# A change to a kernel

A Trainium2 kernel in Tile. Each change is traced through the code before it is run; then its result is given, and at the end why.

## The inputs

From the reference program:

~~~python
D_MODEL = 1024
BATCH = 1
SEQ = 2048
DEPTH = 1
N_META = 16
D_SSD = D_MODEL
SSD_HEAD_DIM = 64
SSD_HEADS = D_SSD // SSD_HEAD_DIM
SSD_GROUPS = 4
SSD_STATE = 128
SSD_CONV_K = 4
SSD_CHUNK = 128
SSD_CONV_DIM = D_SSD + 2 * SSD_GROUPS * SSD_STATE
GLA_HEADS = 4
GLA_DK = D_MODEL // 2
GLA_DV = D_MODEL
GLA_HEAD_K = GLA_DK // GLA_HEADS
GLA_HEAD_V = GLA_DV // GLA_HEADS
GLA_GATE_RANK = 16
GLA_GATE_TEMP = 16.0
GLA_CHUNK = 64
N_BRANCH = 2
D_BRANCH = D_MODEL
IN_WIDTHS = (
    D_SSD,
    SSD_CONV_DIM,
    SSD_HEADS,
    GLA_DK,
    GLA_DK,
    GLA_DV,
    GLA_DV,
    GLA_GATE_RANK,
    N_BRANCH * D_MODEL,
)
N_IN = sum(IN_WIDTHS)
EPS = 1e-6
kernel_name = "hybrid_ssd_gla_gated_merge"
_drawn_inputs = setup_inputs
def setup_inputs(seed: int = 0) -> dict:
    key = jax.random.key(seed)
    ks = jax.random.split(key, 16)
    f32 = jnp.float32
    nrm = jax.random.normal
    x = nrm(ks[0], (BATCH, SEQ, D_MODEL), f32)
    meta_tokens = nrm(ks[1], (N_META, D_MODEL), f32)
    norm_w = 1.0 + 0.02 * nrm(ks[2], (DEPTH, D_MODEL), f32)
    w_in = nrm(ks[3], (DEPTH, D_MODEL, N_IN), f32) * D_MODEL ** -0.5
    conv_w = nrm(ks[4], (DEPTH, SSD_CONV_K, SSD_CONV_DIM), f32) * SSD_CONV_K ** -0.5
    conv_b = 0.02 * nrm(ks[5], (DEPTH, SSD_CONV_DIM), f32)
    dt_init = jnp.exp(jax.random.uniform(ks[6], (DEPTH, SSD_HEADS), f32,
                                         minval=math.log(1e-3), maxval=math.log(1e-1)))
    dt_bias = dt_init + jnp.log(-jnp.expm1(-dt_init))
    a_log = jnp.log(jax.random.uniform(ks[7], (DEPTH, SSD_HEADS), f32, minval=1.0, maxval=16.0))
    d_skip = 1.0 + 0.1 * nrm(ks[8], (DEPTH, SSD_HEADS), f32)
    ssd_norm_w = 1.0 + 0.02 * nrm(ks[9], (DEPTH, D_SSD), f32)
    gla_gate_w2 = nrm(ks[10], (DEPTH, GLA_GATE_RANK, GLA_DK), f32) * GLA_GATE_RANK ** -0.5
    gla_gate_b = 0.5 * nrm(ks[11], (DEPTH, GLA_DK), f32)
    gla_norm_w = 1.0 + 0.02 * nrm(ks[12], (DEPTH, GLA_HEAD_V), f32)
    w_branch = nrm(ks[13], (DEPTH, N_BRANCH, D_BRANCH, D_MODEL), f32) * D_BRANCH ** -0.5
    w_out = nrm(ks[14], (DEPTH, D_MODEL, D_MODEL), f32) * D_MODEL ** -0.5
    final_norm_w = 1.0 + 0.02 * nrm(ks[15], (D_MODEL,), f32)
    return {"x": x, "meta_tokens": meta_tokens, "norm_w": norm_w, "w_in": w_in,
            "conv_w": conv_w, "conv_b": conv_b, "dt_bias": dt_bias, "a_log": a_log,
            "d_skip": d_skip, "ssd_norm_w": ssd_norm_w, "gla_gate_w2": gla_gate_w2,
            "gla_gate_b": gla_gate_b, "gla_norm_w": gla_norm_w, "w_branch": w_branch,
            "w_out": w_out, "final_norm_w": final_norm_w}
def setup_inputs(seed=0):
    import zlib
    import numpy as np
    out = dict(_drawn_inputs(seed))
    spreads = {}
    factors = {'norm_w': 3.013,
     'conv_b': 19.448,
     'ssd_norm_w': 200.0,
     'gla_norm_w': 106.192,
     'final_norm_w': 23.433,
     'd_skip': 62.073}
    for name, (base, spread) in spreads.items():
        noise = np.random.default_rng([zlib.crc32(name.encode()), seed]).standard_normal(out[name].shape)
        drawn = base * np.exp(spread * noise) if base else spread * noise
        out[name] = __import__('jax').numpy.asarray(drawn.astype(out[name].dtype))
    for name, factor in factors.items():
        out[name] = (out[name] * factor).astype(out[name].dtype)
    return out
~~~

## The kernel

This version passes the check below. Parts that the changes do not touch are left out, as marked.

~~~python
from contextlib import ExitStack
import concourse.bass as bass
import concourse.tile as tile
from concourse import mybir
from concourse._compat import with_exitstack
F32 = mybir.dt.float32
F32R = mybir.dt.float32r
BF16 = mybir.dt.bfloat16
U8 = mybir.dt.uint8
AF = mybir.ActivationFunctionType
ALU = mybir.AluOpType
P = 128
D = 1024
KT = 8
META = 16
BLK = 512
NCH = BLK // P
SG = 4
GH = 4
NH = 16
EPS = 1e-6
NWR = 3
NSQ = 5
NT4 = 5
NACT = 8
NC1 = 8
NAS = 6
LATE_G = 2
LEVELS = (64, 32, 16, 8, 4, 2)
NMSK = len(LEVELS) + 1
QSCALE = 128.0 ** -0.5
ITEMP = 1.0 / 16.0
T_SSD = 0
T_GLA = 16
T_GATE = 32
@with_exitstack
def trunk_kernel(ctx: ExitStack, tc: tile.TileContext, xm, xmt, w_feat, w_tok, w_zm, w_br, w_o,
                 cf32, cmsk, pvec, fnw, hvec, gw2, out):
    nc = tc.nc
    seq = xm.shape[0] - META
    nblk = seq // BLK
    cnt = [0]
    def mk(pool, shape, dt, tag, **kw):
        cnt[0] += 1
        return pool.tile(shape, dt, tag=tag, name=f"{tag}_{cnt[0]}", **kw)
    base = ctx.enter_context(tc.tile_pool(name="base", bufs=1))
    wdram = ctx.enter_context(tc.tile_pool(name="wdram", bufs=1, space=bass.MemoryType.DRAM))
    dpool = ctx.enter_context(tc.tile_pool(name="dpool", bufs=2, space=bass.MemoryType.DRAM))
    mhalf = base.tile([P, 4], F32, name="mhalf")
    nc.vector.memset(mhalf, -0.5)
    def left(name):
        return wdram.tile([P, BLK], F32, tag=name, name=name, bufs=1)
    u_left = [[left(f"u_{b}_{kt}") for kt in range(KT)] for b in range(nblk)]
    y_left = [[[left(f"y{n}_{b}_{kt}") for kt in range(KT)] for b in range(nblk)] for n in range(2)]
    HB = BLK // 2
    UNIT = 2 * BLK
    nsb = seq // UNIT
    def make_sums(pool, tag, nb, braw, sums, j, c, store):
        cs = slice(c * HB, (c + 1) * HB)
        pair = [mk(pool, [P, 512], F32, tag, bufs=nb).rearrange("p (i c) -> p i c", i=2) for _ in range(2)]
        for r, (k, t) in zip((t[:, i] for t in pair for i in range(2)), ((0, 1), (0, 0), (1, 1), (1, 0))):
            nc.sync.dma_start(r, braw(4 * k + j, t)[:, cs])
        yield
        (b12, b11), (b22, b21) = [(t[:, 0], t[:, 1]) for t in pair]
        for o, x, y in ((b11, b12, b11), (b12, b22, b12), (b22, b22, b11), (b21, b21, b22)):
            nc.gpsimd.tensor_tensor(o, x, y, op=ALU.subtract)
        yield
        for dst, src in zip(sums, pair):
            store.dma_start(dst[j][:, :, cs], src)
    def new_sums(name):
        return [[wdram.tile([P, 2, BLK], F32, tag=f"{name}_t{i}_{j}", name=f"{name}_t{i}_{j}", bufs=1)
                 for j in range(4)] for i in range(2)]
    def braw_u(s):
        return lambda k, t: u_left[2 * s + t][k]
    def braw_y(n, s):
        return lambda k, t: y_left[n][2 * s + t][k]
    def braw_o(k, t):
        return w_o[t, :, k * BLK:(k + 1) * BLK]
# ... lines 79 to 82 left out
    late = []
# ... lines 84 to 91 left out
    ueven = ctx.enter_context(tc.tile_pool(name="ueven", bufs=KT))
    inputs = ctx.enter_context(ExitStack())
    spool = inputs.enter_context(tc.tile_pool(name="spool", bufs=2))
    uodd = inputs.enter_context(tc.tile_pool(name="uodd", bufs=KT))
    wpool = inputs.enter_context(tc.tile_pool(name="wpool", bufs=3))
    first = ctx.enter_context(ExitStack())
    def pool1(name, bufs):
        return first.enter_context(tc.tile_pool(name=name, bufs=bufs, side="right"))
    bpool, wk, sm, const = pool1("bpool", 1), pool1("wk", 2), pool1("sm", 4), pool1("const", 1)
    pj = ctx.enter_context(tc.tile_pool(name="pj", bufs=3, space=bass.MemoryType.PSUM))
    pt = ctx.enter_context(tc.tile_pool(name="pt", bufs=3, space=bass.MemoryType.PSUM))
    pc = ctx.enter_context(tc.tile_pool(name="pc", bufs=2, space=bass.MemoryType.PSUM))
    def bank(pool, tag):
        return mk(pool, [P, 512], F32, tag)
    cst = const.tile([P, 4, P], F32, name="cst")
# ... lines 107 to 109 left out
    pv = const.tile([P, 118], F32, name="pv")
# ... lines 111 to 117 left out
    ones_r = const.tile([P, P], F32R, name="ones_r")
# ... lines 119 to 122 left out
    s_ssd = const.tile([P, SG, 256], F32, name="s_ssd")
    s_gla = const.tile([P, GH, 256], F32, name="s_gla")
    tails = const.tile([P, 16, 3], F32, name="tails")
    nc.vector.memset(tails, 0.0)
    kept, unsaved = {}, []
    def load_w(key, src):
# ... lines 129 to 132 left out
        else:
# ... lines 134 to 137 left out
            kept[key] = wdram.tile([P, 2, n], F32, tag="k_" + key, name="k_" + key, bufs=1)
# ... lines 139 to 141 left out
    def load_raw(src):
        raw = mk(wpool, [P, 512], F32, "wr", bufs=NWR)[:, :src.shape[-1]]
        nc.sync.dma_start(raw, src)
        return raw
    def save(n):
        while len(unsaved) > n:
            nc.sync.dma_start(*unsaved.pop(0))
    def accum(ps, stat, mov, first, last, **kw):
        (sh, sl), (mh, ml) = stat, mov
        nc.tensor.matmul(ps, sh, mh, start=first, stop=False, **kw)
        nc.tensor.matmul(ps, sh, ml, start=False, stop=False, **kw)
        nc.tensor.matmul(ps, sl, mh, start=False, stop=last, **kw)
    def proj_feat(key, src, segs, moving):
        pss = [bank(pj, "pj") for _ in segs]
        for half in range(2):
            h, lo = load_w(f"{key}_{half}", src[:, half * 512:(half + 1) * 512])
            for k4 in range(4):
                kt = half * 4 + k4
                cs = slice(k4 * P, (k4 + 1) * P)
                for ps, (a, n) in zip(pss, segs):
                    accum(ps[:, :n], (h[:, cs], lo[:, cs]), moving(kt, a, n), kt == 0, kt == KT - 1)
        return pss
    def proj_tok(key, src, u, starts, banks, width=256, per=2, sub=None):
        nq = KT // per
        opened = set()
# ... lines 167 to 179 left out
    def halves_of(pool, tag):
        bks = [bank(pool, tag) for _ in range(2)]
        return bks, [(i // 2, bks[i // 2][:, i % 2 * 256:(i % 2 + 1) * 256]) for i in range(4)]
    def rstd_of(ssq, n, scale):
        r = mk(sm, [P, 4], F32, "rstd")
        nc.vector.tensor_scalar(r[:, :n], ssq, scale, EPS, op0=ALU.mult, op1=ALU.add)
        nc.gpsimd.tensor_tensor(r[:, :n], r[:, :n], mhalf[:, :n], op=ALU.pow)
        return r
    def split(h, lo, src):
        nc.scalar.activation(h, src, AF.Copy)
        nc.vector.tensor_tensor(lo, src, h.bitcast(F32), op=ALU.subtract)
    def u_tile(b):
        return mk(uodd, [P, 2, BLK], F32R, "uo") if b % 2 else mk(ueven, [P, 2, META + BLK], F32R, "ue")
    def load_u(b):
# ... lines 194 to 196 left out
        u = []
        def rows_load(r0, n, i=None):
            xt = mk(wk, [P, D], F32, "tok4", bufs=NT4) if i is None else mk(spool, [P, META + BLK], F32, "acc")[:, :BLK]
            nc.sync.dma_start(xt[:n], xm[r0:r0 + n, :] if i is None else xm[r0:r0 + n, i * BLK:(i + 1) * BLK])
            return xt
        def rstd_rows(ss, n):
            r = mk(sm, [P, 1], F32, "rs1")
            nc.vector.tensor_scalar(r[:n], ss[:n], 1.0 / D, EPS, op0=ALU.mult, op1=ALU.add)
            nc.gpsimd.tensor_tensor(r[:n], r[:n], mhalf[:n, 0:1], op=ALU.pow)
            return r
        def rows_rstd(r0, n, vector):
            ss = mk(sm, [P, 1], F32, "ss")
            xt = rows_load(r0, n)
            if vector:
                nc.vector.scalar_tensor_tensor(xt[:n], xt[:n], 1.0, xt[:n], op0=ALU.mult, op1=ALU.mult,
                                               accum_out=ss[:n])
            else:
                nc.scalar.activation(xt[:n], xt[:n], AF.Square, accum_out=ss[:n])
            return rstd_rows(ss, n)
# ... lines 216 to 265 left out
    def fetch_u(b):
        next_u[b] = yield from load_u(b)
# ... lines 268 to 270 left out
    hv = const.tile([P, 2, NH], F32, name="hv")
    nc.sync.dma_start(hv, hvec)
    hcw = const.tile([P, 16, 4], F32, name="hcw")
    nc.vector.tensor_scalar(hcw, conv_w, 0.5, None, op0=ALU.mult)
    hcb = const.tile([P, 16], F32, name="hcb")
    nc.vector.tensor_scalar(hcb, conv_b, 0.5, None, op0=ALU.mult)
    hsw = const.tile([P, 8], F32, name="hsw")
    nc.vector.tensor_scalar(hsw, ssd_w, 0.5, None, op0=ALU.mult)
    hgw = const.tile([P, 2], F32, name="hgw")
    nc.vector.tensor_scalar(hgw, gla_w, 0.5, None, op0=ALU.mult)
    nega = const.tile([P, NH], F32, name="nega")
    nc.scalar.activation(nega, hv[:, 1], AF.Exp)
    nc.vector.tensor_scalar(nega, nega, -1.0, None, op0=ALU.mult)
    w2 = const.tile([48, 512], F32R, name="w2")
    msk = const.tile([P, NMSK, P], U8, name="msk")
    def late_constants():
        w2r = mk(wk, [P, META + BLK], F32, "act", bufs=NACT)[:48, :512]
        for i in range(3):
            nc.sync.dma_start(w2r[16 * i:16 * i + 16, :], gw2)
        nc.scalar.activation(w2, w2r, AF.Copy)
        nc.vector.tensor_tensor(w2[32:48], w2r[32:48], w2[32:48].bitcast(F32), op=ALU.subtract)
        mstg = mk(wk, [P, D], F32, "tok4", bufs=NT4)[:, :NMSK * P]
        nc.sync.dma_start(mstg, cmsk)
        nc.vector.tensor_copy(msk.rearrange("p l t -> p (l t)"), mstg)
# ... lines 295 to 317 left out
        def t80(tag):
            return mk(sm, [P, 5, NH], F32, tag, bufs=1)[:, :nck]
# ... lines 320 to 327 left out
        nc.scalar.activation(e, e, AF.Exp, scale=-1.0)
# ... lines 329 to 338 left out
        ps = bank(pt, "pt")
        nc.tensor.matmul(ps[:, :nck * NH], tri, x.rearrange("p c h -> p (c h)"), start=True, stop=True)
        nc.vector.tensor_copy(tkc[:, :nck].rearrange("p c h -> p (c h)"), ps[:, :nck * NH])
        ps = bank(pt, "pt")
# ... lines 343 to 354 left out
        ps = bank(pt, "pt")
# ... lines 356 to 407 left out
        for ps, dst in done:
# ... lines 409 to 432 left out
    def fetch_cb(o, g, c):
        cbs[g, c] = cb = mk(spool, [P, 4, P], F32, "cb", bufs=3)
        nc.scalar.dma_start(cb, o.cumd[4 * g:4 * g + 4, c * P:(c + 1) * P].unsqueeze(0).to_broadcast([P, 4, P]))
    def ssd_scan(o, g, feats, zs):
# ... lines 437 to 442 left out
        def hb(t, n):
            return t.unsqueeze(2).to_broadcast([n, 4, 64])
# ... lines 445 to 453 left out
        def meta_state():
            ps = bank(pc, "pc")
            nc.tensor.matmul(ps[:, :256], btm[:META], xw[:META].rearrange("p a c -> p (a c)"),
                             start=True, stop=True)
            nc.vector.tensor_copy(s_ssd[:, g], ps[:, :256])
# ... lines 459 to 466 left out
        ssq = mk(sm, [P, 4], F32, "ssq")
        held = {}
        def before(c):
# ... lines 470 to 484 left out
            bt = mk(wk, [P, P], F32, "bt")
            nc.scalar.activation(bt, ps[:, 256:384], AF.Copy)
            dm = mk(wk, [P, 4, P], F32, "sq", bufs=NSQ)
            for h in range(4):
                nc.scalar.activation(dm[:, h], cb[:, h], AF.Relu, scale=-1.0,
                                     bias=tkc[:, ci, 4 * g + h:4 * g + h + 1])
            nc.scalar.activation(dm, dm, AF.Exp, scale=-1.0)
            nc.vector.tensor_tensor(dm, dm, scm[:, c].unsqueeze(1).to_broadcast([P, 4, P]), op=ALU.mult)
            held[c] = xdt, xw, bt, dm
        def after(c):
            a = m0 + c * P
            ci = ci0 + c
            xdt, xw, bt, dm = held.pop(c)
            py = bank(pc, "pc")
            for h in range(4):
                nc.tensor.matmul(py[:, h * 64:(h + 1) * 64], dm[:, h], xdt[:, h], start=True, stop=True)
            nc.tensor.matmul(py[:, 256:512], cf[:, a:a + P], s_ssd[:, g], start=True, stop=True)
            pst = bank(pc, "pc")
            nc.tensor.matmul(pst[:, :256], bt, xw.rearrange("p a c -> p (a c)"), start=True, stop=True)
            sv = s_ssd[:, g].rearrange("p (h c) -> p h c", c=64)
            nc.gpsimd.tensor_tensor(sv, sv, hb(dec[:, ci, hs], P), op=ALU.mult)
            nc.vector.tensor_tensor(s_ssd[:, g], s_ssd[:, g], pst[:, :256], op=ALU.add)
            yo = mk(wk, [P, 4, 64], F32, "c1", bufs=NC1)
            nc.vector.tensor_tensor(yo, py[:, 256:512].rearrange("p (h c) -> p h c", c=64),
                                    hb(ecu[:, ci, hs], P), op=ALU.mult)
            yof = yo.rearrange("p a c -> p (a c)")
            nc.vector.tensor_tensor(yof, yof, py[:, 0:256], op=ALU.add)
            nc.vector.tensor_tensor(yof, yof, yt[:, c], op=ALU.add)
            nc.vector.tensor_tensor(yt[:, c], yof, zs[:, c], op=ALU.mult)
            jk = mk(wk, [P, 256], BF16, "junk", bufs=1)
            nc.scalar.activation(jk, yt[:, c], AF.Square, accum_out=ssq[:, c:c + 1])
        before(0)
        yield
# ... lines 518 to 525 left out
        yield
        r = rstd_of(ssq, 4, 1.0 / 1024)
        for c in range(NCH):
            nc.scalar.activation(yt[:, c], yt[:, c], AF.Identity, scale=r[:, c:c + 1])
        yield
        for j in range(2):
# ... lines 532 to 534 left out
            yo = mk(wk, [P, BLK], F32, "gg", bufs=4)
            nc.scalar.activation(yo, ps, AF.Identity, scale=hsw[:, 2 * g + j:2 * g + j + 1])
            nc.scalar.dma_start(y_left[0][o.b][2 * g + j], yo)
    def gla_proj(o, h):
# ... lines 539 to 541 left out
        ps, = proj_feat(f"g{t0}", w_feat[t0], o.segs_real, o.mov)
        nc.scalar.activation(qs[:, :BLK], ps, AF.Copy, scale=QSCALE)
        yield
        kf = mk(wk, [P, META + BLK], F32, "act", bufs=NACT)
        for ps, (a, n) in zip(proj_feat(f"g{t0 + 1}", w_feat[t0 + 1], o.segs_all, o.mov), o.segs_all):
# ... lines 547 to 549 left out
        vl = mk(wk, [P, NCH, 256], F32R, "tok4", bufs=NT4)
        vm = None
        pss, places = halves_of(pj, "pj")
        if m0:
            vm = mk(wk, [P, 256], F32, "c1", bufs=NC1)[:META]
            pv5 = bank(pt, "pt")
            places.append((2, pv5[:, :256]))
        yield from proj_tok(f"v{h}", w_tok[SG + h], o.u, o.starts + [0] * o.ci0, places)
        last, gs = o.b == nblk - 1 and h >= LATE_G, []
        if last:
            begin(gla_scan(o, h, qs, kf, (vh, vl), vm, gs, h == GH - 1))
        if m0:
            nc.scalar.activation(vm, pv5[:META, :256], AF.Copy)
        for r, ps in enumerate(pss):
            split(*[t[:, 2 * r:2 * r + 2].rearrange("p c f -> p (c f)") for t in (vh, vl)], ps)
        yield
        if last and h < GH - 1:
            late_g.append(gla_gates(o, h, gs))
            return
        for gen in late_g:
            yield from gen
        late_g.clear()
        yield from gla_gates(o, h, gs)
        if not last:
            begin(gla_scan(o, h, qs, kf, (vh, vl), vm, gs))
    late_g = []
    def gla_gates(o, h, gs):
        t0 = T_GLA + 4 * h
        for j in range(2):
            ps, = proj_feat(f"g{t0 + 2 + j}", w_feat[t0 + 2 + j], o.segs_real, o.mov)
            gg = mk(wk, [P, BLK], F32, "gg", bufs=4)
            nc.scalar.activation(gg, ps, AF.Tanh, scale=0.5)
            nc.vector.scalar_tensor_tensor(gg, gg, 1.0, ps, op0=ALU.add, op1=ALU.mult)
            gs.append(gg)
            yield
    def gla_scan(o, h, qs, kf, vt, vm, gs, last=False):
        m0, tt = o.m0, o.tt
        gf = o.g_all[:, h, :tt]
# ... lines 588 to 592 left out
        gl = mk(sm, [P, NCH + 1], F32, "gl")
        nc.scalar.activation(gl[:, :NCH], grc[:, :, P - 1], AF.Copy, scale=ITEMP)
        if m0:
            nc.scalar.activation(gl[:, NCH:], gf[:, META - 1:META], AF.Copy, scale=ITEMP)
            nc.scalar.activation(kd[:, :META], gf[:, :META], AF.Exp, scale=-ITEMP, bias=gl[:, NCH:])
        for c in range(NCH):
            cs = slice(m0 + c * P, m0 + (c + 1) * P)
            nc.scalar.activation(kd[:, cs], gf[:, cs], AF.Exp, scale=-ITEMP, bias=gl[:, c:c + 1])
        nc.vector.tensor_tensor(kd[:, :tt], kd[:, :tt], kf[:, :tt], op=ALU.mult)
        egl = mk(sm, [P, NCH], F32, "egl")
        nc.scalar.activation(egl, gl[:, :NCH], AF.Exp)
        qg = mk(wk, [P, META + BLK], F32, "act", bufs=NACT)[:, :BLK]
        nc.scalar.activation(qg, gr, AF.Exp, scale=ITEMP)
        nc.vector.tensor_tensor(qg, qg, q, op=ALU.mult)
        xa = mk(wk, [P, 2, P], F32, "c1", bufs=NC1)
        kqs = {}
        def level_in(half):
            nb = BLK // (2 * half)
            npc = P // (2 * half)
            def view(t):
                return t.rearrange("p (b two h) -> p b two h", two=2, h=half)
            def view5(t):
                return t.rearrange("p (r o b two h) -> p r o b two h", o=2, b=npc, two=2, h=half)
# ... lines 616 to 618 left out
            nc.vector.tensor_tensor(
                ex.rearrange("p (b s) -> p b s", s=2 * half), gr.rearrange("p (b s) -> p b s", s=2 * half),
                view(gr)[:, :, 0, half - 1:half].to_broadcast([P, nb, 2 * half]), op=ALU.subtract)
            nc.scalar.activation(ev[:, :, 0], ev[:, :, 0], AF.Exp, scale=-ITEMP)
            nc.scalar.activation(ev[:, :, 1], ev[:, :, 1], AF.Exp, scale=ITEMP)
            nc.vector.tensor_tensor(view(kq)[:, :, 0], ev[:, :, 0], view(k)[:, :, 0], op=ALU.mult)
            for i in range(2):
# ... lines 626 to 628 left out
        def level_out(half):
            kq = kqs.pop(half)
            ps = bank(pc, "pc")
            for r in range(2):
                nc.tensor.matmul(ps[:, r * P:(r + 1) * P], kq[:, 2 * r * P:(2 * r + 1) * P],
                                 kq[:, (2 * r + 1) * P:(2 * r + 2) * P], start=True, stop=True)
            pv2 = ps[:, :256].rearrange("p (r t) -> p r t", t=P)
            if half == 64:
                nc.scalar.activation(xa, pv2, AF.Copy)
            else:
                mi = msk[:, LEVELS.index(half)].unsqueeze(1).to_broadcast([P, 2, P])
                nc.vector.copy_predicated(xa, mi, pv2)
        level_in(64)
        yield
        if m0:
            ps = bank(pt, "pt")
            nc.tensor.transpose(ps[:META, :P], kd[:, :META], ident)
            btm = mk(wk, [P, P], F32, "bt")
            nc.scalar.activation(btm[:META], ps[:META, :P], AF.Copy)
        kdt = []
        def turn_keys():
            ps = bank(pt, "pt")
            for c in range(NCH):
                nc.tensor.transpose(ps[:, c * P:(c + 1) * P], kd[:, m0 + c * P:m0 + (c + 1) * P], ident)
            kdt.extend(mk(wk, [P, NCH, P], F32R, "kdt", bufs=2) for _ in range(2))
            split(*[t.rearrange("p c t -> p (c t)") for t in kdt], ps)
        if not last:
            turn_keys()
        level_in(32)
# ... lines 658 to 660 left out
        if m0:
            ps = bank(pc, "pc")
            nc.tensor.matmul(ps[:, :256], btm[:META], vm, start=True, stop=True)
            nc.vector.tensor_copy(s_gla[:, h], ps[:, :256])
        level_out(32)
# ... lines 666 to 672 left out
        def halves(t):
            return t.rearrange("p (r o b two) -> p r o b two", o=2, b=P // 2, two=2)
        pn = mk(wk, [P, 2, P // 2, 2], F32, "c1", bufs=NC1)
        for i in range(2):
            eo = pn[:, :, :, 1 - i]
            nc.vector.tensor_tensor(eo, halves(gr)[:, :, i, :, 1], halves(gr)[:, :, i, :, 0], op=ALU.subtract)
        nc.scalar.activation(pn, pn, AF.Exp, scale=ITEMP)
        for i in range(2):
            eo = pn[:, :, :, 1 - i]
# ... lines 682 to 686 left out
        for src, n, tg, nb in ((pn.rearrange("p r b o -> p (r b o)"), 256, "c1", NC1), (pd, BLK, "sq", NSQ)):
            hl = [mk(wk, [P, n], F32R, tg, bufs=nb) for _ in range(2)]
            split(*hl, src)
            parts.append((hl, n))
        yield
        level_out(2)
        sums_ = []
        for hl, n in parts:
            ps = bank(pt, "pt")
            for i in range(2):
                nc.tensor.matmul(ps[:, :n], ones_r, hl[i], start=i == 0, stop=i == 1)
            sums_.append(ps)
        nc.vector.copy_predicated(xa, msk[:, len(LEVELS)].unsqueeze(1).to_broadcast([P, 2, P]),
                                  sums_[0][:, :256].rearrange("p (r t) -> p r t", t=P))
        att = mk(wk, [P, NCH, P], F32, "sq", bufs=NSQ)
# ... lines 702 to 708 left out
        yield
        if last:
            turn_keys()
        ps = bank(pt, "pt")
# ... lines 713 to 715 left out
        def advance(c0):
            inc = bank(pc, "pc").rearrange("p (c f) -> p c f", c=2)
            for i in range(2):
                accum(inc[:, i], [t[:, c0 + i] for t in kdt], [t[:, c0 + i] for t in vt], True, True)
            for i in range(2):
                c = c0 + i
                states.append(mk(wk, [P, 256], F32, "c1", bufs=NC1) if c < NCH - 1 else s_gla[:, h])
                nc.vector.scalar_tensor_tensor(states[c + 1], states[c], egl[:, c:c + 1], inc[:, i],
                                               op0=ALU.mult, op1=ALU.add)
        states = [s_gla[:, h]]
        advance(0)
        yield
        ot = mk(wk, [P, NCH, 256], F32, "ot", bufs=1)
        ssq = mk(sm, [P, 4], F32, "ssq")
        for c0 in range(0, NCH, 2):
            two = range(c0, c0 + 2)
            po = bank(pc, "pc").rearrange("p (c f) -> p c f", c=2)
            for i, c in enumerate(two):
                nc.tensor.matmul(po[:, i], qg[:, c * P:(c + 1) * P], states[c], start=True, stop=False)
                accum(po[:, i], [t[:, c] for t in atp], [t[:, c] for t in vt], False, True)
            if c0 == 0:
                advance(2)
            nc.scalar.activation(ot[:, c0:c0 + 2], po, AF.Copy)
            for i, c in enumerate(two):
                jk = mk(wk, [P, 256], BF16, "junk", bufs=1)
                nc.scalar.activation(jk, po[:, i], AF.Square, accum_out=ssq[:, c:c + 1])
            yield
        r = rstd_of(ssq, 4, 1.0 / 256)
        for c in range(NCH):
            nc.scalar.activation(ot[:, c], ot[:, c], AF.Identity, scale=r[:, c:c + 1])
        yield
        for j in range(2):
# ... lines 748 to 755 left out
    def begin(gen):
        begun.append(gen)
    def step():
        running.extend(begun)
        begun.clear()
        for gen in list(running):
            if next(gen, running) is running:
                running.remove(gen)
    def beside_unit(key):
        for j in range(4):
            for c in range(2):
                yield from make_sums(wpool, "wr", NWR, *sums[key], j, c, nc.scalar)
                yield
    early_b = {}
    def first_b():
        loaded = []
        for n in range(KT + 1):
            if n < KT:
                raw = mk(wpool, [P, 512], F32, "wr", bufs=NWR)
                nc.sync.dma_start(raw, u_left[0][n])
                loaded.append(raw)
            if n:
                t = u_tile(0)[:, :, :BLK]
                split(t[:, 0], t[:, 1], loaded[n - 1])
                early_b[1 + (n - 1) // 4, (n - 1) % 4] = t
            yield
    ordered = ExitStack()
    ordered.enter_context(tc.manual_schedule(engines={mybir.EngineType.PE, mybir.EngineType.SP}))
    for b in range(nblk):
        o = new_block(b, next_u[b])
# ... lines 786 to 798 left out
    def pool2(name, bufs, **kw):
        return ctx.enter_context(tc.tile_pool(name=name, bufs=bufs, reuse_waits="tile", **kw))
    bpl = {6: pool2("bops6", 4)}
    rpl = pool2("raws", 1)
    apl = pool2("aops", 6)
    bt_raws = {"early": (rpl, "br0", 1)}
    g_left = [[left(f"g_{b}_{i}") for i in range(16)] for b in range(nblk)]
    p_left = [[left(f"p_{b}_{d}") for d in range(KT)] for b in range(nblk)]
    m_left = [[wdram.tile([P, 4, BLK], F32, tag=f"m_{b}_{j}", name=f"m_{b}_{j}", bufs=1) for j in range(2)]
              for b in range(nblk)]
    class Stage:
        def __init__(self, name, key, npairs, araw, fetch, use):
            self.name, self.npairs, self.araw, self.fetch, self.use = name, npairs, araw, fetch, use
            self.braw, self.sums = sums[key]
            self.b, self.braws, self.a, self.araws, self.ps, self.snap = {}, {}, {}, {}, {}, {}
        def load_b(self, p, j):
            src = {1: lambda j: self.braw(j, 0), 2: lambda j: self.braw(4 + j, 0), 3: lambda j: self.braw(4 + j, 1),
                   4: lambda j: self.sums[1][j][:, 1], 5: lambda j: self.sums[0][j][:, 1],
                   6: lambda j: self.sums[1][j][:, 0], 7: lambda j: self.sums[0][j][:, 0]}[p]
            pool, tag, nb = bt_raws.get("all") or bt_raws["early"]
            raw = self.braws[p, j] = mk(pool, [P, BLK], F32, tag, bufs=nb)
            nc.sync.dma_start(raw, src(j))
        def prep_b(self, p, j):
            raw = self.braws[p, j]
            t = u_tile(0)[:, :, :BLK] if p < 3 else mk(bpl[p], [P, 2, BLK], F32R, f"b{p}")
            nc.scalar.activation(t[:, 0], raw, AF.Copy)
            nc.vector.tensor_tensor(t[:, 1], raw, t[:, 0].bitcast(F32), op=ALU.subtract)
            self.b[p, j] = t
        def load_a(self, n):
            def raw(i, j):
                t = mk(rpl, [P, 4, P], F32, "ar", bufs=8)
                nc.sync.dma_start(t, self.araw(n, i, j))
                return t
            self.araws[n] = [raw(0, 0), raw(1, 0), raw(1, 1), raw(0, 1)]
            self.a[n] = {1: self.araws[n][0], 2: self.araws[n][3]}
        def sum_a(self, n):
            a11, a21, a22, a12 = self.araws.pop(n)
            s1, s2, s4 = [mk(rpl, [P, 4, P], F32, "as", bufs=NAS) for _ in range(3)]
            nc.gpsimd.tensor_tensor(s1, a21, a22, op=ALU.add)
            nc.gpsimd.tensor_tensor(s2, s1, a11, op=ALU.subtract)
            nc.gpsimd.tensor_tensor(a21, a11, a21, op=ALU.subtract)
            nc.gpsimd.tensor_tensor(s4, a12, s2, op=ALU.subtract)
            self.a[n].update({3: s4, 4: a22, 5: s1, 6: s2, 7: a21})
        def prep_a(self, n, p):
            src = self.a[n][p]
            t = mk(apl, [P, 2, 4, P], F32R, "a")
            nc.scalar.activation(t[:, 0], src, AF.Copy)
            latest[:] = [nc.vector.tensor_tensor(t[:, 1], src, t[:, 0].bitcast(F32), op=ALU.subtract)]
            self.a[n][p] = t
        def product(self, n, p, early=False):
            key, pool, tag = {1: ("a", pj, "pj"), 6: ("a",) * 3, 5: ("a",) * 3, 3: ("a",) * 3, 2: ("c", pc, "pc"),
                              7: ("b", pt, "pt"), 4: ("b",) * 3}[p]
            if p in (1, 2, 7):
                self.ps[n, key] = bank(pool, tag)
            ps = self.ps[n, key]
            a = self.a[n][p]
            for j in range(4):
                bt = self.b[p, j]
                accum(ps, (a[:, 0, j], a[:, 1, j]), (bt[:, 0], bt[:, 1]), p in (1, 2, 7) and j == 0, j == 3,
                      skip_group_check=True)
            if p in (1, 6, 5):
                if early and p == 6:
                    return
                self.snapshot(n, p, early)
            if p in DONE:
                key, sn = {2: ("c", 1), 5: ("b", 5), 4: ("b", 6), 3: ("a", None)}[p]
                self.use(n, *DONE[p], self.ps[n, key], self.snap.get((n, sn)))
        def snapshot(self, n, p, early=False):
            sn = (mk(rpl, [P, 4, P], F32, "as", bufs=NAS).rearrange("p k c -> p (k c)") if early
                  else mk(opl, [P, BLK], F32, "sn", bufs=6))
            nc.scalar.activation(sn, self.ps[n, "a"], AF.Copy)
            self.snap[n, p] = sn
    latest, later = [], []
    DONE = {2: (0, 0), 5: (1, 1), 4: (1, 0), 3: (0, 1)}
    stores = []
    def store(dst, src):
        stores.append((dst, src))
    def io():
        return mk(opl, [P, BLK], F32, "io", bufs=8)
    def total(ps, snap):
        if snap is None:
            return ps
        nc.vector.tensor_tensor(snap, snap, ps, op=ALU.add)
        return snap
    def gate_stage(s):
        def use(n, i, t, ps, snap):
            x = total(ps, snap)
            th = io() if snap is None else snap
            nc.scalar.activation(th, x, AF.Tanh, scale=0.5)
            store(g_left[2 * s + t][2 * n + i], th)
        return Stage(f"gate{s}", ("g", s), 8,
                     lambda n, i, j: w_feat[T_GATE + 2 * n + i, :, j * BLK:(j + 1) * BLK].rearrange(
                         "p (k c) -> p k c", c=P), lambda n, i, t: None, use)
    def branch_stage(s, nb):
        got = {}
        def fetch(n, i, t):
            d, b = 2 * n + i, 2 * s + t
            th = io()
            nc.sync.dma_start(th, g_left[b][nb * 8 + d])
            part = None
            if nb:
                part = io()
                nc.sync.dma_start(part, p_left[b][d])
            got[n, i, t] = th, part
        def use(n, i, t, ps, snap):
            d, b = 2 * n + i, 2 * s + t
            th, part = got.pop((n, i, t))
            x = total(ps, snap)
            nc.vector.scalar_tensor_tensor(th, th, 1.0, x, op0=ALU.add, op1=ALU.mult)
            if nb == 0:
                store(p_left[b][d], th)
            else:
                nc.vector.tensor_tensor(part, part, th, op=ALU.add)
                store(m_left[b][d // 4][:, d % 4], part)
        return Stage(f"br{nb}{s}", ("b", nb, s), 4,
                     lambda n, i, j: w_br[nb * 8 + 2 * n + i, :, j * BLK:(j + 1) * BLK].rearrange(
                         "p (k c) -> p k c", c=P), fetch, use)
    def out_stage():
        fns, res, ssq = [], {}, {}
        def last_row(n, i, t):
            return (n, i, t) == (seq // (2 * P) - 1, 0, 1)
        def fetch(n, i, t):
            r0 = (2 * n + i) * P
            r = res[n, i, t] = io()
            nc.sync.dma_start(r, xm[META + r0:META + r0 + P, t * BLK:(t + 1) * BLK])
            if t and len(fns) < 2:
                for hf in range(2):
                    fns.append(mk(opl, [P, BLK], F32, "br", bufs=5))
                    nc.sync.dma_start(fns[hf], fnw[:, hf * BLK:(hf + 1) * BLK].to_broadcast([P, BLK]))
        def use(n, i, t, ps, snap):
            r0 = (2 * n + i) * P
            r = res[n, i, t]
            if snap is not None:
                nc.vector.scalar_tensor_tensor(r, snap, 0.5, r, op0=ALU.mult, op1=ALU.add)
            latest[:] = [nc.vector.scalar_tensor_tensor(r, ps, 0.5, r, op0=ALU.mult, op1=ALU.add)]
            first = (n, i) not in ssq
            if first:
                ssq[n, i] = mk(spl, [P, 2], F32, "ssf")
            q = ssq[n, i]
            jk = mk(spl, [P, BLK], BF16, "junk", bufs=1)
            nc.scalar.activation(jk, r, AF.Square, accum_out=q[:, t:t + 1])
            if last_row(n, i, t):
                scale(n, i, t)
                finish(n, i, t)
        def scale(n, i, t):
            q = ssq[n, i]
            nc.vector.tensor_tensor(q[:, 0:1], q[:, 0:1], q[:, 1:2], op=ALU.add)
            nc.vector.tensor_scalar(q[:, 0:1], q[:, 0:1], 1.0 / D, EPS, op0=ALU.mult, op1=ALU.add)
            nc.gpsimd.tensor_tensor(q[:, 0:1], q[:, 0:1], mhalf[:, 0:1], op=ALU.pow)
        def finish(n, i, t):
            r0 = (2 * n + i) * P
            q = ssq[n, i][:, 0:1]
            if last_row(n, i, t):
                for hf in (1 - t, t):
                    o = res[n, i, hf]
                    nc.vector.tensor_tensor(o, o, fns[hf], op=ALU.mult)
                nc.scalar.activation(res[n, i, 1 - t], res[n, i, 1 - t], AF.Identity, scale=q)
                nc.vector.tensor_scalar(res[n, i, t], res[n, i, t], q, None, op0=ALU.mult)
            else:
                for hf in range(2):
                    o = res[n, i, hf]
                    nc.vector.scalar_tensor_tensor(o, o, q, fns[hf], op0=ALU.mult, op1=ALU.mult)
            for hf in (1 - t, t):
                store(out[r0:r0 + P, hf * BLK:(hf + 1) * BLK], res[n, i, hf])
        def behind(fn, *row):
            with tc.issue_after(latest[0].ins):
                fn(*row)
        for i, (n, p) in enumerate(out_order):
            row = n, *DONE.get(p, (0, 0))
            if p in (3, 4) and not last_row(*row):
                later.append((min(i + 1, len(out_order) - 1), lambda row=row: behind(scale, *row)))
                later.append((min(i + 3, len(out_order) - 1), lambda row=row: behind(finish, *row)))
        return Stage("out", ("o",), seq // (2 * P),
                     lambda n, i, j: m_left[(2 * n + i) // 4][j][:, :, (2 * n + i) % 4 * P:((2 * n + i) % 4 + 1) * P],
                     fetch, use)
    PS = (1, 2, 6, 7, 5, 3, 4)
    def pairs_of(npairs, last=False):
        return [(n + i, p) for n in range(0, npairs, 2)
                for p in (PS[:5] + (4, 3) if last and n == npairs - 2 else PS) for i in range(2)]
    out_order = pairs_of(seq // (2 * P), True)
    stages = []
    for s in range(nsb):
        stages += [gate_stage(s), branch_stage(s, 0), branch_stage(s, 1)]
    stages.append(out_stage())
    order, begins = [], []
    for st in stages:
        begins.append(len(order))
        order += [(st, *np) for np in (out_order if st is stages[-1] else pairs_of(st.npairs))]
    NEARLY = 6
    AHEAD, LOAD = 5, 9
    todo = {}
    def at(pos, fn):
        pos = max(pos, -1)
        todo.setdefault(int(pos // 1), []).append((pos, fn))
    def load_sum_a(st, n):
        st.load_a(n)
        st.sum_a(n)
    for i, (st, n, p) in enumerate(order):
        if p == 1 and i >= NEARLY:
            at(i - LOAD + (n % 2), lambda st=st, n=n: load_sum_a(st, n))
    for si, st in enumerate(stages):
        for q in range(0 if si else 12, 28):
            p, j = PS[q // 4], q % 4
            pos = begins[si] - 12 + 0.8 * q if si else {3: -0.5, 4: 5.5, 5: 6.5, 6: 8.5}[q // 4]
            at(pos - (4 if si else 0.1), lambda st=st, p=p, j=j: st.load_b(p, j))
            at(pos, lambda st=st, p=p, j=j: st.prep_b(p, j))
    for i, (st, n, p) in enumerate(order):
        if i >= NEARLY:
            at(i - AHEAD if i >= AHEAD + NEARLY else -0.95 + 0.1 * i, lambda st=st, n=n, p=p: st.prep_a(n, p))
        if p in DONE:
            at(i - 2, lambda st=st, n=n, p=p: st.fetch(n, *DONE[p]))
    for i, fn in later:
        at(begins[-1] + i, fn)
    for key, st in zip(late, (stages[0], stages[-4])):
        i, end = begins[stages.index(st)] + 9, begins[stages.index(st) + 1] - 16
        for j in range(4):
            for c in range(2):
                def begin_sums(key=key, j=j, c=c, pos=i + (end - i) * (2 * j + c) / 8):
                    def gen():
                        yield from make_sums(opl, "io", 8, *sums[key], j, c, nc.scalar)
                    g = gen()
                    for k in range(3):
                        at(pos + 2 * k, lambda: next(g, None))
                begin_sums()
    def run(i):
        for _, fn in sorted(todo.get(i, []), key=lambda e: e[0]):
            fn()
    def flush(due):
        for dst, src in due:
            nc.scalar.dma_start(dst, src)
    st = stages[0]
    st.b.update(early_b)
    def b_ops(j):
        st.load_b(6, j)
        st.prep_b(6, j)
    def early(n, p):
        st.product(n, p, True)
        flush(stores)
        stores.clear()
    between = {
        0: [lambda: st.load_a(0), lambda: st.load_a(1), lambda: st.load_b(6, 0)],
        1: [],
        2: [lambda: st.prep_a(0, 1), lambda: st.prep_a(1, 1)],
        3: [lambda: early(0, 1), lambda: st.prep_a(0, 2)],
        4: [lambda: st.sum_a(0), lambda: early(1, 1), lambda: st.prep_a(1, 2)],
        5: [lambda: early(0, 2), lambda: st.prep_b(6, 0), lambda: st.load_b(6, 1)],
        6: [lambda: early(1, 2), lambda: st.sum_a(1), lambda: st.prep_b(6, 1), lambda: st.load_b(6, 2)],
        7: [lambda: st.prep_a(0, 6), lambda: st.prep_b(6, 2), lambda: st.load_b(6, 3)],
        8: [lambda: st.prep_b(6, 3), lambda: early(0, 6), lambda: st.prep_a(1, 6)],
        9: [lambda: early(1, 6)],
    }
    k = 0
    while running or begun or k in between:
        for fn in between.get(k, []):
            fn()
        if running or begun:
            step()
        k += 1
    ordered.close()
    first.close()
    bpl.update({p: pool2(f"bops{p}", 4, side="right") for p in (7, 5, 3, 4)})
    opl, spl = pool2("outs", 1, side="right"), pool2("small", 4, side="right")
    bt_raws["all"] = opl, "br", 5
    for n in range(2):
        st.snapshot(n, 6)
    with tc.manual_schedule(engines={mybir.EngineType.SP}):
        run(-1)
        for i, (st, n, p) in enumerate(order):
            if i >= NEARLY:
                due, stores[:] = stores[:], []
                st.product(n, p)
                flush(due)
            run(i)
        for dst, src in stores:
            nc.sync.dma_start(dst, src)
def _layout(inputs):
    import numpy as np
    x = np.asarray(inputs["x"])[0]
    xm = np.concatenate([np.asarray(inputs["meta_tokens"]), x], axis=0)
    w_in = np.asarray(inputs["w_in"])[0]
    f = w_in.dtype
    def tiles(w, width):
        n = w.shape[1] // width
        t = w.reshape(KT, P, n, width).transpose(2, 1, 0, 3)
        return np.ascontiguousarray(t.reshape(n, P, KT * width))
    o_z, o_xs, o_b, o_c, o_dt = 0, 1024, 2048, 2560, 3072
    o_q, o_k, o_v, o_g, o_a, o_m = 3088, 3600, 4112, 5136, 6160, 6176
    def cols(o, n):
        return w_in[:, o:o + n]
    feat = []
    for g in range(SG):
        feat += [cols(o_xs + g * 256, 256), cols(o_b + g * P, P), cols(o_c + g * P, P)]
    for h in range(GH):
        feat += [cols(o_q + h * P, P), cols(o_k + h * P, P), cols(o_g + h * 256, 256)]
    feat += [cols(o_m, 2048)]
    w_zm = tiles(np.concatenate([cols(o_z, 256), cols(o_dt, 16), cols(o_a, 16)], axis=1), 288)[0]
    w_feat = tiles(np.concatenate(feat, axis=1), P)
    w_tok = tiles(np.concatenate([cols(o_z, 1024), cols(o_v, 1024)], axis=1), 256)
    wb = np.asarray(inputs["w_branch"])[0]
    w_br = np.concatenate([tiles(wb[0], P), tiles(wb[1], P)], axis=0)
    w_o = tiles(np.asarray(inputs["w_out"])[0], 512)
    idx = np.arange(P)
    cf32 = np.zeros((P, 4, P), f)
    cf32[:, 0] = np.eye(P)
    cf32[:, 1] = idx[None, :] >= idx[:, None]
    row, col = idx[:, None], idx[None, :]
    cf32[:, 2] = col > row
    cf32[:, 3] = col < row
    cmsk = np.zeros((P, NMSK, P), f)
    cmsk[:, 0] = np.eye(P)
    for i, h in enumerate(LEVELS + (1,)):
        if i:
            cmsk[:, i] = (row // (2 * h) == col // (2 * h)) & (row // h != col // h)
    def pcol(v):
        return v.reshape(-1, P).T
    cw = np.asarray(inputs["conv_w"])[0]
    cb = np.asarray(inputs["conv_b"])[0]
    order = []
    for g in range(SG):
        order += [2 * g, 2 * g + 1, 8 + g, 12 + g]
    cw_t = cw.reshape(4, 16, P)[:, order].transpose(2, 1, 0).reshape(P, 64)
    cb_t = cb.reshape(16, P)[order].T
    d_skip = np.broadcast_to(np.asarray(inputs["d_skip"])[0][None], (P, NH))
    pvec = np.concatenate([pcol(np.asarray(inputs["norm_w"])[0]), cw_t, cb_t,
                           pcol(np.asarray(inputs["ssd_norm_w"])[0]), pcol(np.asarray(inputs["gla_norm_w"])[0]),
                           pcol(np.asarray(inputs["gla_gate_b"])[0]), d_skip], axis=1)
    hvec = np.stack([np.asarray(inputs["dt_bias"])[0], np.asarray(inputs["a_log"])[0]])
    hvec = np.broadcast_to(hvec[None], (P, 2, NH))
    xmt = np.ascontiguousarray(xm.T.reshape(KT, P, -1).transpose(1, 0, 2))
    return {"xm": xm, "xmt": xmt, "w_feat": w_feat, "w_tok": w_tok, "w_zm": w_zm, "w_br": w_br, "w_o": w_o, "cf32": cf32, "cmsk": cmsk.reshape(P, -1),
            "pvec": pvec, "fnw": np.asarray(inputs["final_norm_w"])[None], "hvec": hvec,
            "gw2": np.asarray(inputs["gla_gate_w2"])[0]}
def kernel(**inputs):
    import numpy as _np
    import concourse.bacc as _bacc
    from concourse.bass_utils import run_bass_kernel_spmd as _run
    nc = _bacc.Bacc("TRN2", target_bir_lowering=False, num_devices=1)
    arrays, args = {}, []
    for name, a in _layout(inputs).items():
        a = _np.ascontiguousarray(a)
        arrays[f"in_{name}"] = a
        args.append(nc.dram_tensor(f"in_{name}", a.shape, mybir.dt.from_np(a.dtype), kind="ExternalInput").ap())
    shape = inputs["x"].shape
    args.append(nc.dram_tensor("out_h", shape[1:], F32, kind="ExternalOutput").ap())
    with tile.TileContext(nc, schedule_with_timeline_sim=True) as tc:
        trunk_kernel(tc, *args)
    r = _run(nc, [arrays], core_ids=[0])
    return r.results[0]["out_h"].reshape(shape)
~~~

## The check

Each version is built for the chip and then run in the instruction-level simulator with its race detector on. The run must end, and the outputs must be finite and agree with the reference within bounds. A version can fail by a data race, a semaphore race, a deadlock, NaN or inf, wrong values, a read of memory that it has not written, or a refusal by the build. The simulator fills memory that was never written with NaN and refuses most reads of bytes that still belong to an earlier tile. Tile gives a tile its slot at its first write; tiles of one tag take their slots in the order in which the code first writes them, while other ready work may be reordered; a deadlock over slots is found when the kernel is built.

## Change 1, to the kernel above

~~~diff
--- before.py
+++ after.py
@@ -852,6 +852,14 @@
                 self.ps[n, key] = bank(pool, tag)
             ps = self.ps[n, key]
             a = self.a[n][p]
+            if (self, n, p) == order[-1]:
+                for c in (slice(0, HB), slice(HB, BLK)):
+                    for j in range(4):
+                        bt = self.b[p, j]
+                        accum(ps[:, c], (a[:, 0, j], a[:, 1, j]), (bt[:, 0, c], bt[:, 1, c]), False, j == 3,
+                              skip_group_check=True)
+                    self.use(n, *DONE[p], ps, None, c)
+                return
             for j in range(4):
                 bt = self.b[p, j]
                 accum(ps, (a[:, 0, j], a[:, 1, j]), (bt[:, 0], bt[:, 1]), p in (1, 2, 7) and j == 0, j == 3,
@@ -868,7 +876,7 @@
                   else mk(opl, [P, BLK], F32, "sn", bufs=6))
             nc.scalar.activation(sn, self.ps[n, "a"], AF.Copy)
             self.snap[n, p] = sn
-    latest, later = [], []
+    latest, later, order = [], [], []
     DONE = {2: (0, 0), 5: (1, 1), 4: (1, 0), 3: (0, 1)}
     stores = []
     def store(dst, src):
@@ -914,9 +922,7 @@
                      lambda n, i, j: w_br[nb * 8 + 2 * n + i, :, j * BLK:(j + 1) * BLK].rearrange(
                          "p (k c) -> p k c", c=P), fetch, use)
     def out_stage():
-        fns, res, ssq = [], {}, {}
-        def last_row(n, i, t):
-            return (n, i, t) == (seq // (2 * P) - 1, 0, 1)
+        fns, res, ssq, at_once = [], {}, {}, []
         def fetch(n, i, t):
             r0 = (2 * n + i) * P
             r = res[n, i, t] = io()
@@ -925,49 +931,67 @@
                 for hf in range(2):
                     fns.append(mk(opl, [P, BLK], F32, "br", bufs=5))
                     nc.sync.dma_start(fns[hf], fnw[:, hf * BLK:(hf + 1) * BLK].to_broadcast([P, BLK]))
-        def use(n, i, t, ps, snap):
-            r0 = (2 * n + i) * P
+        def use(n, i, t, ps, snap, cols=None):
             r = res[n, i, t]
             if snap is not None:
                 nc.vector.scalar_tensor_tensor(r, snap, 0.5, r, op0=ALU.mult, op1=ALU.add)
-            latest[:] = [nc.vector.scalar_tensor_tensor(r, ps, 0.5, r, op0=ALU.mult, op1=ALU.add)]
             first = (n, i) not in ssq
             if first:
-                ssq[n, i] = mk(spl, [P, 2], F32, "ssf")
+                ssq[n, i] = mk(spl, [P, 3], F32, "ssf", bufs=8)
             q = ssq[n, i]
             jk = mk(spl, [P, BLK], BF16, "junk", bufs=1)
-            nc.scalar.activation(jk, r, AF.Square, accum_out=q[:, t:t + 1])
-            if last_row(n, i, t):
-                scale(n, i, t)
-                finish(n, i, t)
+            c = cols or slice(0, BLK)
+            k = t + (c.start > 0)
+            latest[:] = [nc.vector.scalar_tensor_tensor(r[:, c], ps[:, c], 0.5, r[:, c], op0=ALU.mult, op1=ALU.add)]
+            nc.scalar.activation(jk[:, c], r[:, c], AF.Square, accum_out=q[:, k:k + 1])
+            row = n, i, t
+            if row == at_once[-1] or (first and (n, i) in [w[:2] for w in at_once[1:]]):
+                if k < 2:
+                    nc.vector.tensor_tensor(r[:, c], r[:, c], fns[t][:, c], op=ALU.mult)
+                if k == 1 and not first:
+                    mean(q)
+                if k == 2:
+                    last = nc.vector.scalar_tensor_tensor(q[:, 0:1], q[:, 2:3], 1.0 / D, q[:, 0:1],
+                                                          op0=ALU.mult, op1=ALU.add)
+                    nc.gpsimd.tensor_tensor(q[:, 0:1], q[:, 0:1], mhalf[:, 0:1], op=ALU.pow)
+                    with tc.issue_after(last.ins):
+                        nc.vector.tensor_tensor(r[:, c], r[:, c], fns[t][:, c], op=ALU.mult)
+                    finish(*row)
+            elif row in at_once:
+                scale(*row)
+                finish(*row)
+        def mean(q):
+            nc.vector.tensor_tensor(q[:, 0:1], q[:, 0:1], q[:, 1:2], op=ALU.add)
+            nc.vector.tensor_scalar(q[:, 0:1], q[:, 0:1], 1.0 / D, EPS, op0=ALU.mult, op1=ALU.add)
         def scale(n, i, t):
             q = ssq[n, i]
-            nc.vector.tensor_tensor(q[:, 0:1], q[:, 0:1], q[:, 1:2], op=ALU.add)
-            nc.vector.tensor_scalar(q[:, 0:1], q[:, 0:1], 1.0 / D, EPS, op0=ALU.mult, op1=ALU.add)
+            mean(q)
             nc.gpsimd.tensor_tensor(q[:, 0:1], q[:, 0:1], mhalf[:, 0:1], op=ALU.pow)
         def finish(n, i, t):
             r0 = (2 * n + i) * P
             q = ssq[n, i][:, 0:1]
-            if last_row(n, i, t):
-                for hf in (1 - t, t):
-                    o = res[n, i, hf]
-                    nc.vector.tensor_tensor(o, o, fns[hf], op=ALU.mult)
-                nc.scalar.activation(res[n, i, 1 - t], res[n, i, 1 - t], AF.Identity, scale=q)
-                nc.vector.tensor_scalar(res[n, i, t], res[n, i, t], q, None, op0=ALU.mult)
+            early, late = res[n, i, 1 - t], res[n, i, t]
+            if (n, i, t) in at_once[1:]:
+                nc.scalar.activation(early, early, AF.Identity, scale=q)
+                if (n, i, t) == at_once[-1]:
+                    nc.vector.tensor_scalar(late, late, q, None, op0=ALU.mult)
+                else:
+                    nc.vector.scalar_tensor_tensor(late, late, q, fns[t], op0=ALU.mult, op1=ALU.mult)
             else:
-                for hf in range(2):
-                    o = res[n, i, hf]
-                    nc.vector.scalar_tensor_tensor(o, o, q, fns[hf], op0=ALU.mult, op1=ALU.mult)
-            for hf in (1 - t, t):
-                store(out[r0:r0 + P, hf * BLK:(hf + 1) * BLK], res[n, i, hf])
+                for o, fn in ((early, fns[1 - t]), (late, fns[t])):
+                    nc.vector.scalar_tensor_tensor(o, o, q, fn, op0=ALU.mult, op1=ALU.mult)
+            for hf, o in ((1 - t, early), (t, late)):
+                store(out[r0:r0 + P, hf * BLK:(hf + 1) * BLK], o)
         def behind(fn, *row):
             with tc.issue_after(latest[0].ins):
                 fn(*row)
         for i, (n, p) in enumerate(out_order):
             row = n, *DONE.get(p, (0, 0))
-            if p in (3, 4) and not last_row(*row):
-                later.append((min(i + 1, len(out_order) - 1), lambda row=row: behind(scale, *row)))
-                later.append((min(i + 3, len(out_order) - 1), lambda row=row: behind(finish, *row)))
+            if p in (3, 4) and i + 4 < len(out_order):
+                later.append((i + 1, lambda row=row: behind(scale, *row)))
+                later.append((i + 3, lambda row=row: behind(finish, *row)))
+            elif p in (3, 4):
+                at_once.append(row)
         return Stage("out", ("o",), seq // (2 * P),
                      lambda n, i, j: m_left[(2 * n + i) // 4][j][:, :, (2 * n + i) % 4 * P:((2 * n + i) % 4 + 1) * P],
                      fetch, use)
@@ -980,7 +1004,7 @@
     for s in range(nsb):
         stages += [gate_stage(s), branch_stage(s, 0), branch_stage(s, 1)]
     stages.append(out_stage())
-    order, begins = [], []
+    begins = []
     for st in stages:
         begins.append(len(order))
         order += [(st, *np) for np in (out_order if st is stages[-1] else pairs_of(st.npairs))]
@@ -1061,7 +1085,7 @@
     bt_raws["all"] = opl, "br", 5
     for n in range(2):
         st.snapshot(n, 6)
-    with tc.manual_schedule(engines={mybir.EngineType.SP}):
+    with tc.manual_schedule(engines={mybir.EngineType.PE, mybir.EngineType.SP}):
         run(-1)
         for i, (st, n, p) in enumerate(order):
             if i >= NEARLY:
~~~

### Trace

1. The diff, hunk by hunk.
- `product`: the last entry of `order` accumulates its `pj` bank in two column halves of `HB` = 256, all `start=False`, with `use` after each half.
- `order` is created earlier, as an empty list.
- `out_stage`: `last_row` goes, `at_once` comes.
- `use`: takes `cols`; tag `ssf` grows to `[P, 3]`, `bufs=8`; `fns` is multiplied in early for some rows; `mean` is split from `scale`; `finish` branches on `at_once`.
- The `later` loop: the last four entries go to `at_once`.
- `begins = []` alone.
- The final `manual_schedule` also holds PE.

2. Which rows land in `at_once`? `seq // (2 * P)` = 8 pairs, so `out_order` has 4 × 7 × 2 = 56 entries. The last fourteen use `PS[:5] + (4, 3)`: 42, 43 are p=1; 44, 45 p=2; 46, 47 p=6; 48, 49 p=7; 50, 51 p=5; then 52 (6,4), 53 (7,4), 54 (6,3), 55 (7,3). `i + 4 < 56` fails from 52 on. Through `DONE`, `at_once` = [(6,1,0), (7,1,0), (6,0,1), (7,0,1)]. It is filled before any `use` runs, so `at_once[-1]` exists. `order[-1]` is (out stage, 7, 3), and `order` is only extended in place.

3. Is `fns` multiplied exactly once into each half? `at_once[1:]` gives the pairs (7,1), (6,0), (7,0).
- Entry 44, row (6,0,0): first, listed, k=0. The Square reads `r`, then `r` takes `fns[0]`. Entry 45 does the same for (7,0,0). `fns` was loaded at the first fetch with t=1.
- Entry 50, (6,1,1): not listed, no multiply. Entry 52, (6,1,0), is `at_once[0]`: `scale`, then the `else` of `finish` applies `q` and `fns` to both halves.
- Entry 51, (7,1,1): first, k=1, takes `fns[1]`; `not first` is false, so no `mean`. Entry 53, (7,1,0): `scale`, `early` gets `q` only, `late` gets `q` and `fns[0]`.
- Entry 54, (6,0,1): `early` gets `q`, `late` gets `q` and `fns[1]`.
Every half gets one factor of each.

4. Entry 55, row (7,0,1), `first` false. First half: `c` = 0:256, k = 1, Square into `q[:, 1:2]`, multiply by `fns[1][:, c]`, `mean(q)` leaves (q0+q1)/1024 + EPS in column 0. Second half: `c.start` = 256, k = 2, Square into `q[:, 2:3]`, then `last` adds q2/1024 to column 0, and the pow follows. Column 2 is read only here, after its write. `finish` scales both halves by `q`. The value is the mean square of 512 + 256 + 256 columns plus EPS, the same quantity as `scale` forms. `slice` objects are truthy, so `cols or slice(0, BLK)` keeps the half.

5. Do the half-width matmuls add onto the partial sum? Bank "a" of pair 7 was opened at entry 43 by `start` on p=1, j=0, over all 512 columns, then p=6 and p=5 added with `start=False`. The Trainium skill, "PSUM — Partial Sum Buffer", states that bits are cleared by a first matmul over the bank, set by any matmul write, and untouched by the last flag or by other engines. Pair 6 holds a different `pj` tile, hence another bank. All bits of the bank are set at entry 55, so both halves accumulate. Operand slices `bt[:, 0, c]` are 256 contiguous float32r columns; `accum` already runs at that width in `advance`.

6. Does the VectorE read of `ps[:, 0:256]` collide with matmuls into `ps[:, 256:512]`? The same page warns that different columns of one bank still collide. Here both accesses are slices of one tile `ps`, written as plain Tile calls outside any critical section, and Tile orders two engines on one bank of a tensor. The read is traced between the two groups, so the second group waits for it. That read depends on the first group and on `res[7,0,1]`, fetched at position 53, neither of which needs the second group. No cycle arises.

7. Slots of `ssf`. A tile lives from the first `use` of a row to its `finish`. In the first group (0,0) and (1,0) start at 2, 3 and end at 13, 14; (0,1), (1,1) start at 8, 9 and end at 15, 16; the next group starts at 16, 17. At most five are live against 8. The tag grows to 8 padded slots in a pool opened after `first.close()`; the growth is small, and the total cannot be formed from the printed lines.

8. Slots of `io`, 8 buffers, two per row. Live at the end: fetches at 42, 43 (p=2), 48, 49 (p=5), 50, 51 (p=4), 52, 53 (p=3), eight tiles for pairs 6 and 7. The previous group's last `finish` runs at 41 + 3 = 44, with its stores flushed at 45. Moving `finish` of rows 52 to 54 from positions 55 into `use` only frees slots sooner. Their stores are flushed after the next `product`; those of entry 55 leave through the final `nc.sync.dma_start` loop. The `junk` tile has one buffer, written once per `use`, and has no reader.

9. Does fixing PE to program order close a cycle? Each `product` is traced after its `prep_a` (i − 5) and `prep_b`. The suspect is a `prep_b` whose slot is freed only by a later matmul. In a four-pair stage, relative to the next stage's start, p=1 of the last group is at −14, −13, and `prep_b(1, 0)` is at −12. For p=2: products −12, −11, prep at −8.8; those two share `ue` with 8 slots. For p=6: −10, −9 against −5.6. For p=7: −8, −7 against −2.4; p=5: −6, −5 against 0.8. Each old operand is released by matmuls traced before the new write. Tag `a` has 6 slots with five prepared ahead plus the current one. Banks: `pj` 3 for two live pairs; `pc` is read out at p=2; `pt` at p=4. Program order is itself a valid schedule here.

10. `issue_after(last.ins)` adds a VectorE edge from the multiply to an instruction traced before it. The multiply also waits for the Square that reads `r[:, c]`, which precedes `last`. `behind` uses `latest[0]`, always an instruction already traced. Moving the `ssq` allocation ahead of the add changes no first write. `scale=q` on ScalarE is a `[P, 1]` fp32 SBUF pointer, and the GpSimd pow touches SBUF only.

11. Weighing. The arithmetic of steps 3 and 4 closes, and no new read precedes its write. The riskiest new access is the read of `ps[:, c]` in the middle of the bank's accumulation; it is closed by `self.use(n, *DONE[p], ps, None, c)` standing between the two groups on the same tile with `start` held `False`. The lesser risk is a slot deadlock under the fixed PE order, which step 9 did not find. The forecast is a pass.

Verdict before the run: it passes the check (chance of passing: 80 in 100).

### Result

The version passed the check. It also gave the right result on a Trainium2 chip.

## Why change 1 passed

A near version read memory that it had not written, or went out of bounds:

~~~text
RuntimeError: Attempt to read data for sbuf tensor ssf_4434_24551 (id: 3551) accessed memory that's potentially conflicting with
  - ssf_4328_23907 (line 45, id: 3457)
~~~

From that version to this one:

~~~diff
--- before.py
+++ after.py
@@ -949,5 +949,5 @@
                 if k < 2:
                     nc.vector.tensor_tensor(r[:, c], r[:, c], fns[t][:, c], op=ALU.mult)
-                if k == 1:
+                if k == 1 and not first:
                     mean(q)
                 if k == 2:
~~~

The fragile place is the new branch in `use` that runs `mean(q)` early. `k = t + (c.start > 0)` equals 1 in two cases that enter the branch: the first half of row (7,0,1), entry 55, and the whole of row (7,1,1), entry 51, where t=1. At entry 55 both `q[:, 0:1]` (entry 45) and `q[:, 1:2]` are written. At entry 51 the row's `ssf` tile is new: p=5 comes before p=4, so only column 1 is written, and column 0 waits for entry 53.

`if k == 1 and not first:` keeps `mean` away from entry 51. The near version had `if k == 1:`, so `tensor_tensor(q[:, 0:1], q[:, 0:1], q[:, 1:2], op=ALU.add)` read column 0 before any write to it. With 16 `ssf` tiles over `bufs=8`, that slot still held an earlier tile's bytes. The message shows this: a read of `ssf_4434_24551` conflicting with `ssf_4328_23907`. It does not name the row; the reader is likely (7,1,1), the only row the two versions treat differently.

The rule comes from the check and its message: most reads of bytes that still belong to an earlier tile are refused, this one among them. The near version on a chip: not run.

The trace in hindsight. Step 3 decided it: at entry 51 it noted "`not first` is false, so no `mean`", the guard the near version lacked. Step 11 ranked the read of `ps[:, c]` riskier than that guard. Step 7's "At most five are live" is a loose bound, not a false one: the four rows of a group are all live from `product` 9 to the `finish` at 13, and when `product` 16 opens the next group only row (1,1) is left, so at most four are live. The pass, with the correct result on a chip, settles the PE-order deadlock of step 9, the space total that step 7 left unformed, and the accumulation in step 5. Step 6 rested on Tile's bank ordering rather than on a line of the kernel.

To carry over. When a branch is keyed on a derived index such as `k = t + (c.start > 0)`, list every call that yields that value, and for each check that every column the branch reads has already been written in that tile.
